# Two-layer hybrid linear-attention and differential-attention network with convolutional gated feed-forward

A Trainium2 kernel in Tile, and a series of changes to it. Each change is traced through the code, then its result is given.

Each of two layers runs projections, gated linear attention, differential attention with a relative bias (`phase_b`), the output projection (`c_blocks`) and a feed-forward part. TensorE multiplies operands split into a high and a low part, with weight units passing through the slots of `WH`/`WL` and a few rows of `MH`/`ML`. The first `NC` feed-forward blocks use `up_block` and `ffn_step`; the remaining ones use seven products per block in `Blocks`, and their results go through `YD` to the down projection. Deferred work sits in the queues `front`, `side` and `idle`, and is issued by `pump`, `need` and `drain`. Code order decides which value a reader gets, and the tracked dependencies between accesses supply the waits.

## The inputs

The reference program's inputs, by name, type and shape:

~~~text
x_prompt: float32 [1, 1024, 1024]
x_sample: float32 [1, 64, 1024]
cache_k: float32 [2, 1, 4, 256, 128]
cache_v: float32 [2, 1, 4, 256, 128]
state_gla: float32 [2, 1, 4, 64, 128]
state_conv: float32 [2, 1, 2, 5632]
t5_table: float32 [32, 4]
w_in: float32 [2, 1024, 3088]
w_gate_up: float32 [2, 16, 256]
b_gate_up: float32 [2, 256]
gla_norm: float32 [2, 128]
lam_params: float32 [2, 4, 64]
diff_norm: float32 [2, 128]
w_out: float32 [2, 1024, 1024]
ln_mix_pre: float32 [2, 1024]
ln_mix_post: float32 [2, 1024]
ln_ffn_pre: float32 [2, 1024]
ln_ffn_post: float32 [2, 1024]
w_ffn_up: float32 [2, 1024, 5632]
conv_w: float32 [2, 3, 5632]
conv_b: float32 [2, 5632]
w_ffn_down: float32 [2, 2816, 1024]
~~~

## The kernel

This version passes the check below. Parts that the changes do not touch are left out, as marked.

~~~python
import math
from collections import deque
from contextlib import ExitStack
import concourse.bass as bass
import concourse.tile as tile
from concourse import mybir
from concourse.masks import make_identity
from concourse._compat import with_exitstack
F32 = mybir.dt.float32
F32R = mybir.dt.float32r
U8 = mybir.dt.uint8
AF = mybir.ActivationFunctionType
ALU = mybir.AluOpType
AX = mybir.AxisListType
D = 1024
SEQ = 1024
DEC = 64
PAST = 256
T = SEQ + DEC
DEPTH = 2
FF = 2816
F2 = 2 * FF
NF = FF // 128
EPS = 1e-6
GROUPS = ((0, 384), (384, 384), (768, 320))
WSLOT = 1088
O_QG, O_KG, O_VG, O_RG, O_GD, O_QD, O_KD, O_VD = 0, 256, 512, 1024, 1536, 1552, 2064, 2576
NK = SEQ + PAST + DEC
BIG = 1.0e30
NC = 4
HT = T // 2
Q = HT // 2
NP = 7 * (NF - NC)
SKIPS = (0, 1)
CHUNKS = ((0, 4), (4, 8), (8, 12), (12, 15), (15, 18))
def t5_bucket(rel):
    n = abs(rel)
    base = 16 if rel > 0 else 0
    if n < 8:
        return base + n
    edges = (8, 12, 16, 23, 32, 46, 64, 91)
    return base + 7 + sum(1 for e in edges if n >= e)
@with_exitstack
def hybrid_kernel(ctx: ExitStack, tc: tile.TileContext,
                  x_prompt, x_sample, cache_k, cache_v, state_gla, state_conv, t5_table,
                  w_in, w_gate_up, b_gate_up, gla_norm, lam_params, diff_norm, w_out,
                  ln_mix_pre, ln_mix_post, ln_ffn_pre, ln_ffn_post,
                  w_ffn_up, conv_w, conv_b, w_ffn_down,
                  y_prompt, y_sample, k_prompt, v_prompt, gla_prompt, conv_prompt,
                  k_sample, v_sample, gla_sample, conv_sample):
    nc = tc.nc
    sb = ctx.enter_context(tc.tile_pool(name="sb", bufs=1))
    pp = ctx.enter_context(tc.tile_pool(name="pp", bufs=1, space=bass.MemoryType.PSUM))
    dr = ctx.enter_context(tc.tile_pool(name="dr", bufs=1, space=bass.MemoryType.DRAM))
    ctx.enter_context(tc.manual_schedule())
    XH = sb.tile([128, 8, T], F32R, name="XH")
    XL = sb.tile([128, 8, T], F32R, name="XL")
    MH = sb.tile([128, 4, T], F32R, name="MH")
    ML = sb.tile([128, 4, T], F32R, name="ML")
    WH = sb.tile([128, 4 * WSLOT], F32R, name="WH")
    WL = sb.tile([128, 4 * WSLOT], F32R, name="WL")
    RAW = sb.tile([128, 2 * WSLOT], F32, name="RAW")
    ACC = sb.tile([128, 8 * T], F32, name="ACC")
    IDR = sb.tile([128, 128], F32R, name="IDR")
    IDN = sb.tile([128, 128], F32, name="IDN")
    RB = sb.tile([128, T], F32, name="RB")
    SQ = sb.tile([128, T], F32, name="SQ")
    TMP = sb.tile([128, 3088], F32, name="TMP")
    OGT = sb.tile([128, 768], F32, name="OGT")
    MSK = sb.tile([128, 2, 128], U8, name="MSK")
    VC = sb.tile([128, DEPTH, 300], F32, name="VC")
    CO = sb.tile([128, 2, 2, 44], F32, name="CO")
    HALO = sb.tile([128, 8, 2], F32, name="HALO")
    ONE = sb.tile([128, 1], F32, name="ONE")
    EPC = sb.tile([128, 1], F32, name="EPC")
    NEGH = sb.tile([128, 4], F32, name="NEGH")
    RS = sb.tile([128, 9], F32, name="RS")
    SML = sb.tile([128, 64], F32, name="SML")
    LAM = sb.tile([128, DEPTH], F32, name="LAM")
    PS = pp.tile([128, 8, 512], F32, name="PS")
    XS = dr.tile([128, 8, T], F32, name="XS")
    QSd = dr.tile([4, 2, 128, T], F32, name="QSd")
    KSd = dr.tile([4, 2, 128, NK], F32, name="KSd")
    VSd = dr.tile([T, 512], F32, name="VSd")
    BNR = dr.tile([4, 129 * 383], F32, name="BNR")
    BND = dr.tile([4, 128, 512], F32, name="BND")
    YD = dr.tile([NF, 128, T], F32, name="YD")
    accv = ACC.rearrange("p (k t) -> p k t", k=8)
    psf = PS.rearrange("p b n -> p (b n)")
    clock = {"pe": 0.0, "dve": 0.0}
    def mm(out, lhsT, rhs, **kw):
        n = 1
        for d in rhs.shape[1:]:
            n *= d
        clock["pe"] += max(0.107, n / 2400.0) if rhs.dtype == F32R else max(0.214, n / 600.0)
        nc.tensor.matmul(out, lhsT, rhs, **kw)
    def flip(out, in_, idn):
        clock["pe"] += 0.109
        nc.tensor.transpose(out, in_, idn)
    act = nc.scalar.activation
    class Vector:
        def __getattr__(self, name):
            op = getattr(nc.vector, name)
            def run(out, *a, **kw):
                n = 1
                for d in (a[0] if name == "tensor_reduce" else out).shape[1:]:
                    n *= d
                clock["dve"] = max(clock["dve"], clock["pe"] - 2.0) + 0.07 + n / 960.0
                return op(out, *a, **kw)
            return run
    V = Vector()
    def f(ap):
        return ap.bitcast(F32)
    pend = []
    side = deque()
    ring = {"banks": (0, 1, 2), "i": 0}
    def bank():
        b = ring["banks"][ring["i"] % len(ring["banks"])]
        ring["i"] += 1
        return b
# ... lines 121 to 127 left out
    def flush():
        while pend:
            pend.pop(0)()
        low_parts()
    front = deque()
    idle = deque()
    def step(q, i=0):
# ... lines 135 to 142 left out
        return v if wait else None
    def pump(n=1, ahead=1.5):
        while front and clock["pe"] >= front[0][1]:
            step(front)
        while n and side and clock["pe"] >= side[0][1] and clock["dve"] < clock["pe"] + ahead:
            step(side)
            n -= 1
        for i, e in enumerate(idle):
            if clock["pe"] >= e[1]:
                step(idle, i)
                break
        low_parts()
    def beside(gen, q=None):
        (side if q is None else q).append([gen, 0.0, None])
    def soon(gen, key, more=0.0):
        front.append([gen, max(clock["pe"] + 1.0, clock["dve"] + 0.5) + more, key])
    done = set()
    def push(key):
        for i, e in enumerate(front):
            if e[2] == key:
                step(front, i)
                break
    def need(key):
        while key not in done:
            for i, e in enumerate(front):
                if e[2] == key:
                    step(front, i)
                    break
            else:
                wait = step(side)
                if wait:
                    need(wait)
    def drain():
        while front or side or idle:
            step(front or side or idle)
    units = []
    st = {"dma": 0, "prep": 0, "t32": 0, "spill": 0}
    def add_unit(dma, slot):
        units.append((dma, slot))
        return len(units) - 1
    def fm_unit(w, c0, slot):
        return add_unit(lambda raw: nc.sync.dma_start(
            raw[:, :1024].rearrange("p (k c) -> p k c", k=8),
            w[:, c0:c0 + 128].rearrange("(k p) c -> p k c", p=128)), slot)
# ... lines 187 to 199 left out
    def down_unit(w, r0, slot):
        return add_unit(lambda raw: nc.sync.dma_start(raw[:, :1024], w[r0:r0 + 128, :]), slot)
    def part_unit(w, ja, jb, m, slot):
        n = jb - ja
        units.append((lambda raw: nc.sync.dma_start(
# ... lines 205 to 207 left out
    def fetch(n):
        while st["dma"] <= min(n, len(units) - 1):
            u = st["dma"]
            units[u][0](RAW[:, (u % 2) * WSLOT:(u % 2 + 1) * WSLOT])
            st["dma"] += 1
# ... lines 213 to 220 left out
    def wsl(hl, u, a, n):
        s = units[u][1]
        if any(x[0] == u for x in lows):
            low_parts()
        if s >= 4:
            return (MH, ML)[hl][:, s - 4, a:a + n]
        return (WH, WL)[hl][:, s * WSLOT + a:s * WSLOT + a + n]
    def width(u):
        return units[u][2] if len(units[u]) > 2 else 1024
    def prep(u, a, b):
        fetch(u)
        low_parts()
        src = RAW[:, (u % 2) * WSLOT + a:(u % 2) * WSLOT + b]
        hi, lo = wsl(0, u, a, b - a), wsl(1, u, a, b - a)
        act(hi, src, AF.Copy)
        lows.append((u, lo, src, f(hi), b == width(u)))
    def want(n):
        n = min(n, len(units) - 1)
        while st["prep"] <= n:
            u = st["prep"]
            prep(u, st.pop("part", 0), width(u))
            st["prep"] += 1
            if u + 1 not in held:
                fetch(u + 1)
    def want_part(b):
        prep(st["prep"], 0, b)
        st["part"] = b
    PASSES = ((0, 0), (0, 1), (1, 0))
    def fm_block(u, g, rhs, evict, passes=PASSES, cut=8):
        t0, n = GROUPS[g]
        b = bank()
        i = 0
        for ks in (range(cut), range(cut, 8)):
            for w, hl in passes:
                for k in ks:
                    mm(PS[:, b, :n], wsl(w, u, k * 128, 128), rhs(k, hl, t0, n),
                       start=i == 0, stop=i == 23)
                    i += 1
        defer(lambda: evict(b))
    def tt(t):
        return t * 128 if t < 8 else T - 128
# ... lines 262 to 271 left out
    def xrhs(k, hl, t0, n):
        return (XH, XL)[hl][:, k, t0:t0 + n]
# ... lines 274 to 291 left out
    def vec_cols(l, which):
        s = SQ[:, l * 512:(l + 1) * 512].rearrange("p (a c) -> p a c", a=4)
        for a in which:
            n = 36 if a == 3 else 88
# ... lines 296 to 298 left out
    def cw(l, i, u):
        c = i * 44 + u
        return VC[:, l, c:c + 1]
    def cb(l, u):
        return VC[:, l, 132 + u:133 + u]
    def ln(l, i, k):
        return VC[:, l, 264 + i * 8 + k:265 + i * 8 + k]
    lay = []
    sl = {"n": 0}
    def nxt(k=1):
        v = sl["n"] % 4
        sl["n"] += k
        return v
    for l in range(DEPTH):
        L = {}
        W = w_in[l]
        L["base"] = sl["n"] % 4
        def kq(h, slots):
            L["kd", h] = fm_unit(W, O_KD + h * 128, slots[0])
            L["qd", h] = fm_unit(W, O_QD + h * 128, slots[1])
        kq(0, (nxt(), nxt()))
        kq(1, (nxt(), nxt()))
        kq(2, (4, 5))
        L["vg0"] = slab_units(W, O_VG, nxt(2), extra=O_GD)
        L["rg0"] = slab_units(W, O_RG, nxt(2))
        L["kg0"] = fm_unit(W, O_KG, nxt())
        L["qg0"] = fm_unit(W, O_QG, nxt())
        L["vd0"] = slab_units(W, O_VD, nxt(2))
        L["vg1"] = slab_units(W, O_VG + 256, nxt(2))
        L["rg1"] = slab_units(W, O_RG + 256, nxt(2))
        L["kg1"] = fm_unit(W, O_KG + 128, nxt())
        L["qg1"] = fm_unit(W, O_QG + 128, nxt())
        L["vd1"] = slab_units(W, O_VD + 256, nxt(2))
        kq(3, (nxt(), nxt()))
        L["wo"] = [(m, fm_unit(w_out[l], m * 128, nxt())) for m in (0, 1, 2, 3, 4, 5, 6, 7, 0, 1, 2, 3, 4, 5, 6, 7)]
        for j in range(NC):
            a, b = (6, 7) if j == 2 else (nxt(), nxt())
            L["up", j] = fm_unit(w_ffn_up[l], j * 128, a)
            fm_unit(w_ffn_up[l], FF + j * 128, b)
        L["prod"] = [nxt() for _ in range(NP)]
        for c, (ja, jb) in enumerate(CHUNKS):
            for m in range(8):
                L["dnc", c, m] = part_unit(w_ffn_down[l], ja, jb, m, nxt())
            nxt(c in SKIPS)
        held.update((L["dnc", 0, 0], L["dnc", 0, 1]))
        for j in range(18, NF):
            L["dn", j] = down_unit(w_ffn_down[l], j * 128, nxt())
        held.add(L["wo"][1][1])
        lay.append(L)
    def ssum(g, b):
        for j in range(3):
            t0 = tt(3 * g + j)
            mm(PS[:, b, j:j + 1], SQ[:, t0:t0 + 128], ONE, start=True, stop=True)
    def rstd(g, b, dst):
        act(dst, PS[:, b, 0:3], AF.Identity, scale=1.0 / D, bias=EPC)
        nc.gpsimd.tensor_tensor(dst, dst, NEGH[:, 0:3], ALU.pow)
    def bcast(g, b, src):
        for j in range(3):
# ... lines 357 to 359 left out
        if g < 2:
            act(RB[:, t0:t0 + n], PS[:, b, :n], AF.Copy)
        else:
            act(RB[:, t0:t0 + 256], PS[:, b, :256], AF.Copy)
            act(RB[:, SEQ:T], PS[:, b, 320:384], AF.Copy)
    def residual(g):
        t0, n = GROUPS[g]
        nc.sync.dma_start(f(XH[:, :, t0:t0 + n]), XS[:, :, t0:t0 + n])
    def acc_norm(g):
        c = SML[:, 3 * (g % 2):3 * (g % 2) + 3]
        ssum(g, 5)
        rstd(g, 5, c)
        yield 1.6
        bcast(g, 6, c)
        done.add(("acc", g))
        yield
    def chain(l, g, which, tag):
        t0, n = GROUPS[g]
        sqb = TMP[:, 2316:3084].rearrange("p (r t) -> p r t", r=2)
        nl, nw = (l, 2) if which == 1 else (l + 1, 0)
        rb = RB[:, t0:t0 + n]
        sq = SQ[:, t0:t0 + n]
        while ("acc", g) not in done:
            yield "acc", g
        done.remove(("acc", g))
        def a(k):
            return accv[:, k, t0:t0 + n]
# ... lines 387 to 398 left out
        if which == 1:
# ... lines 400 to 411 left out
            while (tag, "rs", g) not in done:
                yield tag, "rs", g
            def low(k):
                x = XH[:, k, t0:t0 + n]
                V.tensor_tensor(XL[:, k, t0:t0 + n], a(k), f(x), ALU.subtract)
# ... lines 417 to 455 left out
        def x_half(i, b):
            turn(f(XH), i, b)
            act(stages[i], PS[:, b], AF.Copy)
# ... lines 459 to 494 left out
    XST = ACC[:, 0:4096].rearrange("p (r c) -> p r c", r=4)
    XWT = ACC[:, 4096:6144].rearrange("p (r c) -> p r c", r=2)
    XTT = ACC[:, 6144:8192].rearrange("p (r c) -> p r c", r=2)
# ... lines 498 to 555 left out
    def lam_cols():
        ORW = TMP[0:1, 2562:2690]
# ... lines 558 to 577 left out
    TB = sb.tile([128, 128], F32, name="TB")
# ... lines 579 to 586 left out
    E = [ACC[:, i * T:(i + 1) * T] for i in range(3)]
    GV = ACC[:, 3264:5568].rearrange("p (t c) -> p t c", t=9)
    GR = ACC[:, 5568:7872].rearrange("p (t c) -> p t c", t=9)
    SR = ACC[:, 7872:8384].rearrange("p (r c) -> p r c", r=4)
    KE = ACC[:, 8384:8640].rearrange("p (r c) -> p r c", r=2)
    GDT = SQ
    T32 = TMP[:, 0:768].rearrange("p (r c) -> p r c", r=2)
    KOUT = TMP[:, 768:1152]
    ASB = TMP[:, 1152:1664].rearrange("p (r h c) -> p r h c", r=2, h=2)
    VEV = TMP[:, 1664:2176].rearrange("p (r c) -> p r c", r=2)
    SPB = TMP[:, 1664:2432]
    OG = OGT.rearrange("p (r c) -> p r c", r=3)
    GDS = TMP[:, 3072:3088]
    WGU = TMP[0:16, 2720:2848]
    SST = TMP[:, 2720:2848]
    SQJ = TMP[:, 2848:2976]
    DECC = TMP[:, 2976:2993]
    GL = TMP[:, 2993:3010]
# ... lines 605 to 644 left out
        def bk(t, i):
            return 4 + 2 * (t % 2) + i
# ... lines 647 to 729 left out
        def ev(b):
            act(GV[:, t], PS[:, b, 0:256], AF.Copy, scale=RS[:, t:t + 1])
            if p == 0:
                act(GDS, PS[:, b, 256:272], AF.Copy, scale=RS[:, t:t + 1])
# ... lines 734 to 740 left out
        def ev(b):
            act(GR[:, t], PS[:, b, 0:256], AF.Copy, scale=RS[:, t:t + 1])
# ... lines 743 to 745 left out
        def ev(b):
            for i in (1, 2):
                e = E[i][:, t0:t0 + n]
                V.tensor_tensor(e, PS[:, b, :n], e, ALU.mult)
# ... lines 750 to 752 left out
        def ev(b):
            e = E[0][:, t0:t0 + n]
            V.scalar_tensor_tensor(e, PS[:, b, :n], 0.125, e, ALU.mult, ALU.mult)
# ... lines 756 to 767 left out
    def next_t32(n):
        st["t32"] += 1
        return T32[:, st["t32"] % 2, :n]
    def ev_qd(l, h, g):
        t0, n = GROUPS[g]
        def ev(b):
            x = next_t32(n)
            V.scalar_tensor_tensor(x, PS[:, b, :n], -0.125, RB[:, t0:t0 + n], ALU.mult, ALU.mult)
            split_out(x, n, [(0, n, QSd[h, :, :, t0:t0 + n])], h == 3)
# ... lines 777 to 779 left out
        def ev(b):
            x = next_t32(n)
            V.tensor_tensor(x, PS[:, b, :n], RB[:, t0:t0 + n], ALU.mult)
            cols = [(0, n, t0)] if g < 2 else [(0, 256, t0), (256, 64, SEQ + PAST)]
            split_out(x, n, [(a, w, KSd[h, :, :, c:c + w]) for a, w, c in cols], h == 3)
            def kout():
                b2 = bank()
                for j in range(3):
                    w = 64 if 3 * g + j == 8 else 128
                    flip(PS[:w, b2, j * 128:(j + 1) * 128], x[:, j * 128:j * 128 + w], IDN)
                if g < 2:
                    act(KOUT, PS[:, b2, 0:384], AF.Copy)
                    nc.scalar.dma_start(k_prompt[l, 0, h, t0:t0 + 384].rearrange("(a p) c -> p a c", p=128),
                                      KOUT.rearrange("p (a c) -> p a c", a=3))
                else:
                    act(KOUT[:, 0:256], PS[:, b2, 0:256], AF.Copy)
                    act(KOUT[0:64, 256:384], PS[0:64, b2, 256:384], AF.Copy)
                    nc.gpsimd.dma_start(k_prompt[l, 0, h, t0:t0 + 256].rearrange("(a p) c -> p a c", p=128),
                                      KOUT[:, 0:256].rearrange("p (a c) -> p a c", a=2))
                    nc.gpsimd.dma_start(k_sample[l, 0, h], KOUT[0:64, 256:384])
            later.append(kout)
# ... lines 801 to 807 left out
    def cache_prep(l):
        c = TMP[:, 1664:2176].rearrange("p (h a c) -> p h a c", h=2, a=2)
        def load(h):
            nc.sync.dma_start(c[:, h % 2], cache_k[l, 0, h].rearrange("(a p) c -> p a c", p=128))
        load(0)
# ... lines 813 to 822 left out
        def ev(b):
            x = VEV[:, t % 2]
            act(x, PS[:, b, 0:256], AF.Copy, scale=RS[:, t:t + 1])
            x3 = x.rearrange("p (h c) -> p h c", h=2)
            if t < 8:
                nc.sync.dma_start(v_prompt[l, 0, 2 * s:2 * s + 2, t * 128:(t + 1) * 128].rearrange("h t c -> t h c"), x3)
                nc.sync.dma_start(VSd[t * 128:(t + 1) * 128, s * 256:(s + 1) * 256], x)
            else:
                nc.sync.dma_start(v_sample[l, 0, 2 * s:2 * s + 2].rearrange("h t c -> t h c"), x3[64:])
                nc.sync.dma_start(VSd[SEQ:T, s * 256:(s + 1) * 256], x[64:])
# ... lines 833 to 853 left out
    def kcols(k, k0, n):
        return k[0][:, k0:k0 + n] if k0 < SEQ else k[1][:, k0 - SEQ:k0 - SEQ + n]
    VB = ACC[:, 0:2816].rearrange("p (r t c) -> p r t c", r=2, t=11)
    P0 = ACC[:, 2816:5888].rearrange("p (r c) -> p r c", r=3)
    P1 = ACC[:, 5888:7936].rearrange("p (r c) -> p r c", r=2)
    AT = TMP[:, 0:2048].rearrange("p (r c) -> p r c", r=2)
    OD = TMP[:, 2048:2560].rearrange("p (r c) -> p r c", r=4)
    OSQ = TMP[:, 2560:2688]
# ... lines 862 to 884 left out
    C_STEPS = (0, 1, 1, 1, 1)
    PERMS = ((8, 2, 3, 4, 6, 5, 7, 1, 0),) * 3 + ((2, 1, 0, 4, 6, 5, 7, 3, 8),)
    WANTS = (27, 27)
    def phase_b(l, wo, head_hook, after=lambda: None):
        items = [(h, i) for h in range(4) for i in PERMS[h]]
        half = []
        for h, i in items:
            small_k = i < 4 or i == 8
            half.append(sum(1 for x in half if x is not None) % 2 ^ 1 if small_k else None)
        def geom(j):
            h, i = items[j]
            if i == 8:
                return 64, 320, SEQ, 0, [(0, SEQ, 128, None), (128, SEQ + 128, 192, 0)]
            K = (i + 1) * 128
            w = K if K <= 256 else 224
            far = K - w
            n0 = far if far <= 288 else min(512, far - (256 if far > 512 else 0))
            base = 512 - n0 if far > 288 else 0
            pieces = [(base, 0, n0, None)] if far else []
            if far > n0:
                pieces.append((512, n0, far - n0, None))
            pieces.append((base + far, far, w, 256 - w))
            return 128, K, i * 128, base, pieces
        def sview(j, m):
            rows, K, q0, base, pieces = geom(j)
            o = m * 1024 + base + 512 * (half[j] or 0)
            return psf[:rows, o:o + K]
        def S(j, m):
            h, i = items[j]
            rows, K, q0, base, pieces = geom(j)
            q, kh, kl, bn = stacks(l, h)
            lq = q[m][:, q0:q0 + rows]
# ... lines 917 to 924 left out
        def small(j, a, n=1):
            o = 16 + (j % 6) * 8 + a
            return SML[:geom(j)[0], o:o + n]
        def MIN(j, m):
            V.tensor_reduce(small(j, m), sview(j, m), AX.X, ALU.min)
        def EXP(j, m):
            rows, K = geom(j)[:2]
            dst = (P0[:rows, j % 3, :K], P1[:rows, j % 2, :K])[m]
            act(dst, sview(j, m), AF.Exp, bias=small(j, m), scale=-1.0, accum_out=small(j, 2 + m))
        def C1(j):
            V.reciprocal(small(j, 4, 2), small(j, 2, 2))
        def C2(j):
            V.tensor_scalar(small(j, 6), small(j, 2), small(j, 5), LAM[:geom(j)[0], l:l + 1], ALU.mult, ALU.mult)
# ... lines 938 to 941 left out
        def TR(j):
            rows, K = geom(j)[:2]
            for k0 in range(0, K, 128):
                w = min(128, K - k0)
                flip(PS[:w, 4 + (half[j] or k0 // 512), k0 % 512:k0 % 512 + rows], P0[:rows, j % 3, k0:k0 + w], IDN[:rows, :rows])
        def EV(j):
# ... lines 948 to 967 left out
        def O1(j):
            rows = geom(j)[0]
            act(OD[:rows, j % 4], PS[:rows, 6 + j % 2, 0:128], AF.Copy, scale=small(j, 4))
        def O2(j):
            rows = geom(j)[0]
            act(OSQ[:rows], OD[:rows, j % 4], AF.Square, accum_out=small(j, 7))
# ... lines 974 to 980 left out
        def OT(j):
            rows = geom(j)[0]
            flip(PS[:, 6 + j % 2, 128:128 + rows], OD[:rows, j % 4], IDN[:rows, :rows])
# ... lines 984 to 992 left out
        N = len(items)
# ... lines 994 to 1011 left out
    EX = TMP[:, 0:772].rearrange("p (r c) -> p r c", r=2)
# ... lines 1013 to 1020 left out
    def sq_add(src, g, first):
        t0, n = GROUPS[g]
        sq = SQ[:, t0:t0 + n]
        if first:
            act(sq, src, AF.Square)
# ... lines 1026 to 1032 left out
    def ev_wo(m, g, first, last):
        t0, n = GROUPS[g]
        def ev(b):
            act(accv[:, m, t0:t0 + n], PS[:, b, :n], AF.Copy)
            sq_add(PS[:, b, :n], g, first)
            if last:
                sq_flush()
        return ev
    CV = TMP[:, 772:2316].rearrange("p (r c) -> p r c", r=4)
    fl = {"q": [], "n": 0}
    def ffn_step(l, new):
        q = fl["q"]
        q.insert(0, new)
        mid = q[1] if len(q) > 1 else None
        del q[3:]
        tail = []
        if new is not None:
            b, j, s, g = new["b"], new["j"], new["s"], new["g"]
            t0, n = GROUPS[g]
            u = j + s * NF
            fl["n"] += 1
            e = EX[:, fl["n"] % 2]
            hal = HALO[:, 2 * (j % 4) + s]
            if g == 0:
                V.memset(e[:, 0:2], 0.0)
            else:
                V.tensor_copy(e[:, 0:2], hal)
            if g < 2:
                act(e[:, 2:2 + n], PS[:, b, :n], AF.Copy)
                tail.append((hal, e[:, n:n + 2]))
                w = n
            else:
                V.tensor_copy(e[:, 258:260], VC[:, l, 176 + u:176 + u + 45:44])
                act(e[:, 2:258], PS[:, b, :256], AF.Copy)
                act(e[:, 260:324], PS[:, b, 256:320], AF.Copy)
                tail.append((CO[:, 0, :, u], e[:, 256:258]))
                tail.append((CO[:, 1, :, u], e[:, 322:324]))
                w = 322
            c = CV[:, fl["n"] % 4, 0:w]
            act(c, e[:, 0:w], AF.Identity, bias=cb(l, u), scale=cw(l, 0, u))
            new.update(e=e, c=c, w=w, u=u, t0=t0, n=n)
        if mid is not None:
            e, c, w, u = mid["e"], mid["c"], mid["w"], mid["u"]
            V.scalar_tensor_tensor(c, e[:, 1:1 + w], cw(l, 1, u), c, ALU.mult, ALU.add)
        for a in tail:
            V.tensor_copy(*a)
        if mid is not None:
            V.scalar_tensor_tensor(c, e[:, 2:2 + w], cw(l, 2, u), c, ALU.mult, ALU.add)
            if mid["s"] == 0:
                act(c, c, AF.Gelu_apprx_tanh)
            else:
                y, n, g = q[2]["c"], mid["n"], mid["g"]
                if g < 2:
                    V.tensor_tensor(y[:, :n], y[:, :n], c, ALU.mult)
                else:
                    V.tensor_tensor(y[:, :256], y[:, :256], c[:, :256], ALU.mult)
                    V.tensor_tensor(y[:, 256:320], y[:, 258:322], c[:, 258:322], ALU.mult)
                nc.gpsimd.dma_start(YD[mid["j"], :, mid["t0"]:mid["t0"] + n], y[:, :n])
    def fresh(l):
        for k in range(4):
            b11, b12 = accv[:, k, :HT], accv[:, k, HT:]
            b21, b22 = accv[:, k + 4, :HT], accv[:, k + 4, HT:]
            V.tensor_tensor(b11, b12, b11, ALU.subtract)
            act(MH[:, k, :HT], b11, AF.Copy)
            yield
            V.tensor_tensor(b12, b22, b12, ALU.subtract)
            V.tensor_tensor(b22, b22, b11, ALU.subtract)
            act(MH[:, k, HT:], b22, AF.Copy)
            yield
            V.tensor_tensor(ML[:, k, :HT], b11, f(MH[:, k, :HT]), ALU.subtract)
            V.tensor_tensor(b21, b21, b22, ALU.subtract)
            yield
            V.tensor_tensor(ML[:, k, HT:], b22, f(MH[:, k, HT:]), ALU.subtract)
            yield
        done.add(("fresh", l))
        yield
    T3 = WH.rearrange("p (a k t) -> p a k t", a=2, k=4)
    def late_split(i):
        k = i % 4
        if i < 4:
            src, hi, lo = accv[:, k, HT:], T3[:, 0, k], T3[:, 1, k]
        else:
            src, hi, lo = accv[:, k + 4, :HT], XH[:, k, HT:], XL[:, k, HT:]
        act(hi, src, AF.Copy)
        return lambda: V.tensor_tensor(lo, src, f(hi), ALU.subtract)
    SG = [accv[:, 0:4, i * 128:(i + 1) * 128] for i in range(4)]
    EB = (ACC[:, 4340:5432], ACC[:, 5432:6524])
    CB = (ACC[:, 6524:7614], ACC[:, 7614:8704])
    P1S, U4S, U2S = OGT[:, 0:HT], TMP[:, 2316:2316 + HT], TMP[:, 0:HT]
    def two(ap):
        return ap.rearrange("p (s t) -> p s t", s=2)
    class Blocks:
        def __init__(self, l):
            self.l = l
            self.n = NF - NC
            self.slots = lay[l]["prod"]
            self.lows = {}
        def start(self):
            self.off = ring["banks"][(ring["i"] - 1) % 6] // 2 + 1
        def bank(self, p):
            return (p + self.off) % 4 * 2
        def raw(self, n):
            if (self.n - n) % 2:
                return RB[:, :1024], SQ[:, :1024]
            return RAW[:, :1024], RAW[:, WSLOT:WSLOT + 1024]
        def load(self, n):
            if n < self.n:
                for s, r in enumerate(self.raw(n)):
                    c0 = s * FF + (NC + n) * 128
                    nc.sync.dma_start(r.rearrange("p (k c) -> p k c", k=8),
                                      w_ffn_up[self.l][:, c0:c0 + 128].rearrange("(k p) c -> p k c", p=128))
        def part(self, p):
            s = self.slots[p] * WSLOT
            return [WL[:, s + i * 512:s + i * 512 + 512] for i in range(2)]
        def prep(self, p):
            n, i = divmod(p, 7)
            if n >= self.n:
                return
            a, b = [r.rearrange("p (k c) -> p k c", k=8) for r in self.raw(n)]
            a11, a12, a21, a22 = a[:, :4], a[:, 4:], b[:, :4], b[:, 4:]
            s1, s2, s4, s3 = SG
            src = (a11, s2, s1, s4, s3, a12, a22)[i]
            if i == 1:
                V.tensor_tensor(s1, a21, a22, ALU.add)
                V.tensor_tensor(s2, s1, a11, ALU.subtract)
            if i == 3:
                V.tensor_tensor(s4, a12, s2, ALU.subtract)
            if i == 4:
                V.tensor_tensor(s3, a11, a21, ALU.subtract)
            hi, lo = [x.rearrange("p (k c) -> p k c", k=4) for x in self.part(p)]
            act(hi, src, AF.Copy)
            self.lows[p] = (lo, src, f(hi))
        def low(self, p):
            if p in self.lows:
                V.tensor_tensor(*self.lows.pop(p), ALU.subtract)
        def rhs(self, i, k, hl, s):
            X, M = (XH, XL)[hl], (MH, ML)[hl]
            c = slice(s * Q, s * Q + Q)
            d = slice(HT + s * Q, HT + s * Q + Q)
            return (X[:, k, c], M[:, k, d], M[:, k, c], X[:, k + 4, d], T3[:, hl, k, c], X[:, k + 4, c], X[:, k, d])[i]
        def mms(self, p):
# ... lines 1174 to 1202 left out
        def evict(self, p):
            if p < 0:
                return
            n, i = divmod(p, 7)
            b = self.bank(p)
            out = PS[:, b:b + 2, :Q]
            if i == 0:
                act(two(P1S), out, AF.Copy)
            elif i == 1:
                V.tensor_tensor(two(U2S), out, two(P1S), ALU.add)
            elif i == 2:
                V.tensor_tensor(two(U4S), out, two(U2S), ALU.add)
            elif i == 3:
                self.second(0, b, U4S)
            elif i == 4:
                self.second(1, b, U4S)
                V.tensor_tensor(two(U2S), out, two(U2S), ALU.add)
            else:
                s = i - 5
                V.tensor_tensor(two(EB[s][:, 2:2 + HT]), out, two((P1S, U2S)[s]), ALU.add)
                self.ends(s, n)
        def conv(self, p):
            n, i = divmod(p, 7)
            if i == 6 and n < self.n:
                self.tap(0, 0, n)
            n -= 1
            if n < 0 or i > 4:
                return
            if i == 0:
                self.tap(1, 0, n)
                self.tap(0, 1, n)
            elif i == 1:
                self.tap(0, 2, n)
            elif i == 2:
                act(CB[0], CB[0], AF.Gelu_apprx_tanh)
                self.tap(1, 1, n)
            elif i == 3:
                self.tap(1, 2, n)
            else:
                y, c = CB
                V.tensor_tensor(y[:, :SEQ], y[:, :SEQ], c[:, :SEQ], ALU.mult)
                V.tensor_tensor(y[:, SEQ:T], y[:, SEQ + 2:T + 2], c[:, SEQ + 2:T + 2], ALU.mult)
                nc.gpsimd.dma_start(YD[NC + n], y[:, :T])
    def y_home(j):
        c = next((i for i, (ja, jb) in enumerate(CHUNKS) if ja <= j < jb), 5)
        r = j - (CHUNKS + ((18, NF),))[c][0]
        return ((MH, ML, r), (XH, XL, r), (XH, XL, 4 + r), (MH, ML, r), (XH, XL, r), (MH, ML, r))[c]
    def like(ap, src):
        return two(ap) if len(src.shape) > 2 else ap
    def y_load(j, dst):
        nc.sync.dma_start(dst, like(YD[j], dst))
    def y_high(j, src):
        h, _, r = y_home(j)
        act(like(h[:, r], src), src, AF.Copy)
    def y_low(j, src):
        h, lo, r = y_home(j)
        V.tensor_tensor(like(lo[:, r], src), src, f(like(h[:, r], src)), ALU.subtract)
    def y_both(j, src):
        y_high(j, src)
        y_low(j, src)
    def ev_dn(first, last, m, g):
        t0, n = GROUPS[g]
        def ev(b):
            a = accv[:, m, t0:t0 + n]
            if first:
                act(a, PS[:, b, :n], AF.Copy)
            else:
                V.tensor_tensor(a, PS[:, b, :n], a, ALU.add)
            if last:
                sq_add(a, g, m == 0)
                if m == 7:
                    sq_flush()
                if l + 1 == DEPTH:
                    act(a, a, AF.Copy, scale=ln(l, 3, m))
        return ev
    def part_mms(b, c, m, g):
        t0, n = GROUPS[g]
        ja, jb = CHUNKS[c]
        u = L["dnc", c, m]
        i = 0
        for j in (0, 2, 1, 3) if c == 0 else range(ja, jb):
            h, lo, r = y_home(j)
            for w, hl in PASSES:
                mm(PS[:, b, :n], wsl(w, u, (j - ja) * 128, 128), (h, lo)[hl][:, r, t0:t0 + n],
                   start=i == 0, stop=i == 3 * (jb - ja) - 1)
                i += 1
    def dn_mms(b, fs, m, g, first, last):
        t0, n = GROUPS[g]
        tot = len(fs) * 3
        i = 0
        for jj in fs:
            for w, hl in ((0, 0), (0, 1), (1, 0)):
                mm(PS[:, b, :n], wsl(w, L["dn", jj], m * 128, 128), (MH, ML)[hl][:, jj - 18, t0:t0 + n],
                   start=first and i == 0, stop=last and i == tot - 1)
                i += 1
    def conv_out(l):
        yield 6.0
        for i in range(4):
            flip(PS[0:44, 6, i * 128:(i + 1) * 128], CO[:, i // 2, i % 2], IDN)
        o = TMP[0:44, 772:1284]
        V.tensor_copy(o, PS[0:44, 6])
        for s, dst in ((0, conv_prompt), (1, conv_sample)):
            nc.sync.dma_start(dst[l, 0].rearrange("r (a p) -> a r p", p=128),
                              o[:, s * 256:s * 256 + 256].rearrange("a (r p) -> a r p", r=2))
        yield
    V.memset(RS, 1.0)
    starts = [start_tile(t) for t in range(9)]
    nc.scalar.dma_start(SQ[0:8, 384:512], ln_mix_pre[0].rearrange("(a p) -> a p", p=128))
    def ln_first():
        flip(PS[:, 3, :8], SQ[0:8, 384:512], IDN[:8, :8])
        V.tensor_copy(VC[:, 0, 264:272], PS[:, 3, :8])
    def vec_first():
        vec_loads(0)
        nc.sync.dma_start(TB, t5_table.rearrange("b h -> (b h)").partition_broadcast(128))
    START = "l12f013fw2110w223b05w4bw0bbww4363vb5b5744b65668b7bV7b7b88b8bsb"
# ... lines 1318 to 1323 left out
    for l in range(DEPTH):
        L = lay[l]
# ... lines 1326 to 1331 left out
            def ev(b):
                if l:
                    need((tag, "rs", g))
                elif h == 0 and kind == "kd":
                    bcast(g, 3, RS[:, 3 * g:3 * g + 3])
                e(b)
# ... lines 1338 to 1407 left out
        def vd_block(s, t):
            tm_block(L["vd%d" % s], t, 256, ev_vd(l, s, t))
# ... lines 1410 to 1443 left out
        for t in range(9):
            vd_block(1, t)
            if t in (2, 6):
                want(L["kd", 3] + (t > 2))
            pump()
        load_q(l, 0)
        load_k(l, 0, ((0, 0),))
        load_k(l, 0, ((0, 1),), (1,))
        for kind in ("kd", "qd"):
            for g in range(3):
                if kind == "qd" and g == 2:
                    drain()
                kq_block(kind, 3, g)
                if kind == "qd" and g == 0:
                    load_k(l, 0, ((0, 1), (1, 0)), (0,))
                if kind == "qd" and g == 1:
                    need(("gla", l, 1, 10))
                    load_v(l, 0)
                pump()
        load_k(l, 0, ((1, 0), (1, 1)), (1,))
        load_k(l, 0, ((1, 1),), (0,))
# ... lines 1465 to 1480 left out
        def c_blocks():
            ring["banks"] = (0, 1, 2, 3, 4, 7)
            for g in range(3):
                residual(g)
            for n, (g, i, w) in enumerate(plan):
                m, u = L["wo"][i]
                if w:
                    want(wo[0] + w)
                fm_block(u, g, wo_rhs, ev_wo(m, g, n % 8 == 0, n % 8 == 7))
                yield
                pump(3)
                if n % 8 == 7:
                    flush()
                    soon(acc_norm(g), ("acc", g))
                    beside(chain(l, g, 1, tag))
        tag = ("C", l)
        blocks = c_blocks()
        steps = iter(C_STEPS)
        def c_start():
            for _ in range(next(steps, 0)):
                next(blocks)
        phase_b(l, wo, hook, c_start)
        for _ in blocks:
            pass
        def up_block(j, s, g):
            need((tag, "x", g))
            fm_block(L["up", j] + s, g, xrhs, lambda b: ffn_step(l, {"b": b, "j": j, "s": s, "g": g}))
        u0 = L["up", 0]
        for g in range(3):
            for i, j in enumerate((0, 1, 2) if g < 2 else (2, 0, 1)):
                for s in range(2):
                    up_block(j, s, g)
                    if g == 0 and i < 2:
                        want(u0 + 2 * i + 2 + s)
                    if g == 2 and i == 1:
                        want(u0 + 6 + s)
                    if (g, i, s) == (2, 0, 0):
                        beside(fresh(l))
                    pump(3)
        blk = Blocks(l)
        for g in range(3):
            for s in range(2):
                up_block(3, s, g)
                if (g, s) == (0, 0):
                    blk.load(0)
                elif (g, s) == (1, 1):
                    blk.prep(0)
                elif (g, s) == (2, 0):
                    need(("fresh", l))
                    drain()
                    blk.low(0)
                    blk.prep(1)
                pump(3)
        blk.low(1)
        blk.start()
        for p in range(NP):
            n, i = divmod(p, 7)
            blk.mms(p)
            if p == 0:
                flush()
                blk.load(1)
                blk.prep(2)
                blk.low(2)
            elif p < 3:
                ffn_step(l, None)
            if p == 4:
                for e in EB:
                    V.memset(e[:, 0:2], 0.0)
            blk.evict(p - 1)
            blk.prep(p + 3)
            blk.conv(p)
            if p < 4:
                lows2 = [late_split(2 * p), late_split(2 * p + 1)]
                for x in lows2:
                    x()
            blk.low(p + 3)
            if i == 4:
                blk.load(n + 2)
            if n == blk.n - 1:
                d0 = L["dnc", 0, 0]
                ys = (TMP[:, HT:HT + T], two(RB), accv[:, 0:2, HT:], two(SQ))
                if i == 0:
                    held.difference_update((d0, d0 + 1))
                    fetch(d0 + 1)
                    for j in (0, 2):
                        y_load(j, ys[j])
                elif i == 3:
                    y_both(0, ys[0])
                elif i == 4:
                    y_load(1, ys[1])
                    y_load(3, ys[3])
                    y_both(2, ys[2])
                elif i == 5:
                    want(d0)
                    y_both(1, ys[1])
                elif i == 6:
                    want(d0 + 1)
                    y_both(3, ys[3])
        ring["i"] = (2, 4, 0, 0)[blk.bank(NP - 1) // 2]
        left = [lambda: (blk.evict(NP - 1), blk.conv(NP))]
        left += [lambda p=p: blk.conv(p) for p in range(NP + 1, NP + 5)]
        for c, (ja, jb) in enumerate(CHUNKS):
            nx = range(*CHUNKS[c + 1]) if c + 1 < len(CHUNKS) else range(18, NF)
            for m in range(8):
                for g in range(3):
                    b = bank()
                    part_mms(b, c, m, g)
# ... lines 1588 to 1590 left out
                    if g == 0:
                        want(L["dnc", c, m] + 2)
                    for i, j in enumerate(nx):
                        buf = (RB, SQ)[i % 2]
                        at = (m, g) == (i + 2 if i < 2 else i + 3, 0), (m, g) == (i + 2 if i < 2 else i + 3, 1)
                        if at[0]:
                            y_high(j, buf)
                        if at[1]:
                            y_low(j, buf)
                            if i < 2 and i + 2 < len(nx):
                                y_load(nx[i + 2], buf)
                        if i < 2 and (m, g) == (0, 2):
                            y_load(j, buf)
        for g in range(3):
            residual(g)
        n = L["dn", 18]
        flush()
        want(n + 3)
        beside(conv_out(l), idle)
        for g in range(3):
            ahead = range(6) if g == 0 else ()
            bs = {m: bank() for m in ahead}
            for m in ahead:
                dn_mms(bs[m], (18, 19), m, g, True, False)
                pump()
            for m in range(8):
                if m in bs:
# ... lines 1618 to 1639 left out
_INS = ['x_prompt', 'x_sample', 'cache_k', 'cache_v', 'state_gla', 'state_conv', 't5_table', 'w_in', 'w_gate_up', 'b_gate_up', 'gla_norm', 'lam_params', 'diff_norm', 'w_out', 'ln_mix_pre', 'ln_mix_post', 'ln_ffn_pre', 'ln_ffn_post', 'w_ffn_up', 'conv_w', 'conv_b', 'w_ffn_down']
_OUTS = [((1, 1024, 1024), 'float32'), ((1, 64, 1024), 'float32'),
# ... lines 1642 to 1645 left out
def kernel(**inputs):
# ... lines 1647 to 1653 left out
    for name in _INS:
        a = _np.ascontiguousarray(inputs[name])
        arrays[f"in_{name}_dram"] = a
        args.append(nc.dram_tensor(f"in_{name}_dram", a.shape, _mybir.dt.from_np(a.dtype), kind="ExternalInput").ap())
    for i, (shape, dtype) in enumerate(_OUTS):
        dt = _mybir.dt.from_np(_np.dtype(dtype))
        args.append(nc.dram_tensor(f"out_{i}_dram", shape, dt, kind="ExternalOutput").ap())
# ... lines 1661 to 1665 left out
~~~

## The check

Each version is built for the chip and then run in the instruction-level simulator with its race detector on. The run must end, and the outputs must be finite and agree with the reference within bounds. A version can fail by a data race (a PSUM bank conflict among them), a semaphore race, a deadlock, NaN or inf, wrong values, a read of memory that it has not written, or a refusal by the build. The simulator fills memory that was never written with NaN and refuses most reads of bytes that still belong to an earlier tile. Tile gives a tile its slot at its first write; tiles of one tag take their slots in the order in which the code first writes them, while other ready work may be reordered; a deadlock over slots is found when the kernel is built.

## Change 1, to the kernel above

~~~diff
--- before.py
+++ after.py
@@ -896,10 +896,10 @@
             if i == 8:
                 return 64, 320, SEQ, 0, [(0, SEQ, 128, None), (128, SEQ + 128, 192, 0)]
             K = (i + 1) * 128
-            w = K if K <= 256 else 224
+            w = min(256, K)
             far = K - w
-            n0 = far if far <= 288 else min(512, far - (256 if far > 512 else 0))
-            base = 512 - n0 if far > 288 else 0
+            n0 = far if far <= 256 else min(512, far - (256 if far > 512 else 0))
+            base = 512 - n0 if far > 256 else 0
             pieces = [(base, 0, n0, None)] if far else []
             if far > n0:
                 pieces.append((512, n0, far - n0, None))
~~~

The change widens the biased near block of a score row in `geom` to `min(256, K)` columns and moves the thresholds for `n0` and `base` from 288 to 256. Two things are to be checked: whether the pieces for every `i` cover `K` columns contiguously from `base` with none crossing a PSUM bank, and whether the offset `256 - w` still selects the bias columns matching each near block.

`K = (i + 1) * 128` runs from 128 to 1024, and a matmul output must stay inside one bank of 512 fp32 columns (the Trainium skill, "PSUM — Partial Sum Buffer"). For `i` 0 and 1 `far` is 0 and one piece covers `K`. The others, as start+length, are: `i` 2: 0+128, 128+256; `i` 3: 0+256, 256+256; `i` 4: 128+384, 512+256; `i` 5: 0+512, 512+256; `i` 6: 128+384, 512+256, 768+256; `i` 7: 0+512, 512+256, 768+256. Each list runs without a gap from `base` to `base + K`, and none crosses column 512. The `small_k` items keep `base` 0 and at most 512 columns, so the `half` shift leaves them in one bank.

A 256-column near block starts at key `q0` − 128 and takes bias column 0. That is the pairing of `i` 1; `i` 0 takes columns from 128 for key `q0`, and the fixed list of `i` 8 agrees. The nearest far key lies 129 positions back, and `t5_bucket` is constant from 91, so every `None` piece stays in one bucket.

Verdict: it passes the check.

Result: the version passed the check.

## Change 2, to the kernel above

~~~diff
--- before.py
+++ after.py
@@ -1280,7 +1280,7 @@
         ja, jb = CHUNKS[c]
         u = L["dnc", c, m]
         i = 0
-        for j in (0, 2, 1, 3) if c == 0 else range(ja, jb):
+        for j in range(ja, jb):
             h, lo, r = y_home(j)
             for w, hl in PASSES:
                 mm(PS[:, b, :n], wsl(w, u, (j - ja) * 128, 128), (h, lo)[hl][:, r, t0:t0 + n],
@@ -1488,7 +1488,7 @@
                     want(wo[0] + w)
                 fm_block(u, g, wo_rhs, ev_wo(m, g, n % 8 == 0, n % 8 == 7))
                 yield
-                pump(3)
+                pump()
                 if n % 8 == 7:
                     flush()
                     soon(acc_norm(g), ("acc", g))
~~~

The change makes `part_mms` visit the first chunk's rows in ascending order and lets `c_blocks` call `pump()` with one side step instead of three. Two things are to be checked: whether work left longer in `side`, `chain` included, still runs before `XH`, `XL`, `RB`, `SQ` or `TMP` is read or overwritten, and whether each `MH`/`ML` row is written before `part_mms` reads it.

`side` is served from its head, and `chain(l, g, 1, tag)` joins it once per group. `up_block` opens with `need((tag, "x", g))`, whose loop steps `side`, or a matching `front` entry, until the key is in `done`; its matmuls read `XH` and `XL` after that. Meanwhile `ffn_step` writes `EX` and `CV`, `TMP` columns 0 to 2316, below the chain's `sqb` at 2316:3084. `fresh(l)`, which rewrites `ACC`, queues behind the chains. `blk.n` is 18, so `raw(0)` is `RAW`; `RB` and `SQ` are refilled first by `blk.load(1)`, after `drain()` has emptied all three queues. `U4S` at `TMP` 2316 and `late_split` into `XH` also follow it. Fewer side steps per pump outrun nothing.

For `j` 0 to 3 `y_home` gives row `j` of `MH`/`ML`. `y_both` writes rows 0, 2, 1, 3 at `i` 3, 4, 5, 6 of the last block, all ahead of the loop over `CHUNKS`. The slice `(j - ja) * 128` travels with `j`, and `i` counts the same 12 matmuls for start and stop, so only the order of a sum changes.

Verdict: it passes the check.

Result: the version passed the check.

## Change 3, on top of change 1

~~~diff
--- before.py
+++ after.py
@@ -27,11 +27,11 @@
 O_QG, O_KG, O_VG, O_RG, O_GD, O_QD, O_KD, O_VD = 0, 256, 512, 1024, 1536, 1552, 2064, 2576
 NK = SEQ + PAST + DEC
 BIG = 1.0e30
-NC = 4
+NC = 3
 HT = T // 2
 Q = HT // 2
 NP = 7 * (NF - NC)
-SKIPS = (0, 1)
+SKIPS = (0, 1, 2)
 CHUNKS = ((0, 4), (4, 8), (8, 12), (12, 15), (15, 18))
 def t5_bucket(rel):
     n = abs(rel)
@@ -70,7 +70,7 @@
     MSK = sb.tile([128, 2, 128], U8, name="MSK")
     VC = sb.tile([128, DEPTH, 300], F32, name="VC")
     CO = sb.tile([128, 2, 2, 44], F32, name="CO")
-    HALO = sb.tile([128, 8, 2], F32, name="HALO")
+    HALO = sb.tile([128, 4, 2], F32, name="HALO")
     ONE = sb.tile([128, 1], F32, name="ONE")
     EPC = sb.tile([128, 1], F32, name="EPC")
     NEGH = sb.tile([128, 4], F32, name="NEGH")
@@ -332,9 +332,8 @@
         kq(3, (nxt(), nxt()))
         L["wo"] = [(m, fm_unit(w_out[l], m * 128, nxt())) for m in (0, 1, 2, 3, 4, 5, 6, 7, 0, 1, 2, 3, 4, 5, 6, 7)]
         for j in range(NC):
-            a, b = (6, 7) if j == 2 else (nxt(), nxt())
-            L["up", j] = fm_unit(w_ffn_up[l], j * 128, a)
-            fm_unit(w_ffn_up[l], FF + j * 128, b)
+            L["up", j] = fm_unit(w_ffn_up[l], j * 128, nxt())
+            fm_unit(w_ffn_up[l], FF + j * 128, nxt())
         L["prod"] = [nxt() for _ in range(NP)]
         for c, (ja, jb) in enumerate(CHUNKS):
             for m in range(8):
@@ -1052,7 +1051,7 @@
             u = j + s * NF
             fl["n"] += 1
             e = EX[:, fl["n"] % 2]
-            hal = HALO[:, 2 * (j % 4) + s]
+            hal = HALO[:, 2 * (j % 2) + s]
             if g == 0:
                 V.memset(e[:, 0:2], 0.0)
             else:
@@ -1132,7 +1131,7 @@
         def bank(self, p):
             return (p + self.off) % 4 * 2
         def raw(self, n):
-            if (self.n - n) % 2:
+            if n % 2 == 0:
                 return RB[:, :1024], SQ[:, :1024]
             return RAW[:, :1024], RAW[:, WSLOT:WSLOT + 1024]
         def load(self, n):
@@ -1280,7 +1279,7 @@
         ja, jb = CHUNKS[c]
         u = L["dnc", c, m]
         i = 0
-        for j in (0, 2, 1, 3) if c == 0 else range(ja, jb):
+        for j in range(ja, jb):
             h, lo, r = y_home(j)
             for w, hl in PASSES:
                 mm(PS[:, b, :n], wsl(w, u, (j - ja) * 128, 128), (h, lo)[hl][:, r, t0:t0 + n],
@@ -1488,7 +1487,7 @@
                     want(wo[0] + w)
                 fm_block(u, g, wo_rhs, ev_wo(m, g, n % 8 == 0, n % 8 == 7))
                 yield
-                pump(3)
+                pump()
                 if n % 8 == 7:
                     flush()
                     soon(acc_norm(g), ("acc", g))
@@ -1505,32 +1504,35 @@
         def up_block(j, s, g):
             need((tag, "x", g))
             fm_block(L["up", j] + s, g, xrhs, lambda b: ffn_step(l, {"b": b, "j": j, "s": s, "g": g}))
-        u0 = L["up", 0]
         for g in range(3):
-            for i, j in enumerate((0, 1, 2) if g < 2 else (2, 0, 1)):
+            for j in range(2):
                 for s in range(2):
                     up_block(j, s, g)
-                    if g == 0 and i < 2:
-                        want(u0 + 2 * i + 2 + s)
-                    if g == 2 and i == 1:
-                        want(u0 + 6 + s)
-                    if (g, i, s) == (2, 0, 0):
+                    if g == 0 and j == 0:
+                        want(L["up", 1] + s)
+                    if g == 2 and s + 2 * j in (1, 2):
+                        want(L["up", 1] + 1 + s + 2 * j)
+                    if (g, j, s) == (2, 0, 0):
                         beside(fresh(l))
-                    pump(3)
+                    pump(2)
         blk = Blocks(l)
-        for g in range(3):
-            for s in range(2):
-                up_block(3, s, g)
-                if (g, s) == (0, 0):
-                    blk.load(0)
-                elif (g, s) == (1, 1):
-                    blk.prep(0)
-                elif (g, s) == (2, 0):
-                    need(("fresh", l))
-                    drain()
-                    blk.low(0)
-                    blk.prep(1)
-                pump(3)
+        for j in range(2, NC):
+            for g in range(3):
+                for s in range(2):
+                    up_block(j, s, g)
+                    if j + 1 < NC:
+                        if g == 0:
+                            want(L["up", j] + 2 + s)
+                    elif (g, s) == (0, 0):
+                        blk.load(0)
+                    elif (g, s) == (1, 1):
+                        blk.prep(0)
+                    elif (g, s) == (2, 0):
+                        need(("fresh", l))
+                        drain()
+                        blk.low(0)
+                        blk.prep(1)
+                    pump(2)
         blk.low(1)
         blk.start()
         for p in range(NP):
@@ -1558,24 +1560,28 @@
                 blk.load(n + 2)
             if n == blk.n - 1:
                 d0 = L["dnc", 0, 0]
-                ys = (TMP[:, HT:HT + T], two(RB), accv[:, 0:2, HT:], two(SQ))
+                ys = TMP[:, 544:544 + T]
                 if i == 0:
+                    y_load(0, ys)
+                elif i == 3:
+                    y_high(0, ys)
+                    y_low(0, ys)
+                    y_load(3, ys)
+                elif i == 4:
+                    y_load(1, RB)
+                    y_load(2, SQ)
                     held.difference_update((d0, d0 + 1))
                     fetch(d0 + 1)
-                    for j in (0, 2):
-                        y_load(j, ys[j])
-                elif i == 3:
-                    y_both(0, ys[0])
-                elif i == 4:
-                    y_load(1, ys[1])
-                    y_load(3, ys[3])
-                    y_both(2, ys[2])
                 elif i == 5:
                     want(d0)
-                    y_both(1, ys[1])
+                    y_high(1, RB)
+                    y_low(1, RB)
                 elif i == 6:
                     want(d0 + 1)
-                    y_both(3, ys[3])
+                    y_high(2, SQ)
+                    y_low(2, SQ)
+                    y_high(3, ys)
+                    y_low(3, ys)
         ring["i"] = (2, 4, 0, 0)[blk.bank(NP - 1) // 2]
         left = [lambda: (blk.evict(NP - 1), blk.conv(NP))]
         left += [lambda p=p: blk.conv(p) for p in range(NP + 1, NP + 5)]
~~~

The change lowers `NC` to three, halves `HALO`, and reworks the up-projection loop, weight slots, `raw` buffers, y staging and pumping to match. Two things are to be checked: whether `RB` and `SQ` hold nothing that `chain` still reads when `blk.load(0)` fills them, and whether each `HALO` entry, indexed by `j % 2`, keeps its block's columns until that block's next group reads them.

The first loop takes `j` 0 and 1 through all three groups, so `need((tag, "x", g))` has returned for every group before `blk.load(0)`, which follows `up_block(2, 0, 0)`. That key releases matmuls on `XH` and `XL`, the values for which `chain` uses `rb` and `sq`. `fresh(l)`, queued behind it, touches only `ACC`, `MH` and `ML`. `RB` and `SQ` are therefore free, and block 1 goes to `RAW` after `flush()`.

While `j` 0 and 1 alternate, they own `HALO` entries 0, 1 and 2, 3. `j` 2 runs alone afterwards, begins with the memset at `g == 0`, and reads only entries it wrote one group earlier.

The weight units of `j` 0, 1, 2 take slots 2, 3, 0, 1, 2, 3. Those of `j` 2 are prepared after `up_block(0, 1, 2)` and `up_block(1, 0, 2)`, when `j` 0 has no matmul left. None lies in `MH`/`ML`, so `fresh` destroys no weights. Rows 0 to 3 are staged by `i == 6` of the last block, before `part_mms` reads them in ascending order.

Verdict: it passes the check.

Result: the version passed the check.

## Change 4, to the kernel above

~~~diff
--- before.py
+++ after.py
@@ -1052,7 +1052,7 @@
             u = j + s * NF
             fl["n"] += 1
             e = EX[:, fl["n"] % 2]
-            hal = HALO[:, 2 * (j % 4) + s]
+            hal = HALO[:, 2 * (j % 2) + s]
             if g == 0:
                 V.memset(e[:, 0:2], 0.0)
             else:
~~~

The change indexes `HALO` in `ffn_step` by `j % 2` instead of `j % 4`, so four of its eight entries are used. Two things are to be checked: whether the entry read into `e[:, 0:2]` was last written by the same `j` and `s` in the preceding group, and whether blocks of `j` equal to 3 find their entry untouched by other blocks between groups.

`NC` is 4, and the first up-projection loop visits `j` in the order 0, 1, 2 for `g` 0 and 1, then 2, 0, 1 for `g` 2. With `2 * (j % 2) + s`, `j` 0 and `j` 2 share entries 0 and 1. In group 0 `j` 0 stores its last two columns through `tail.append((hal, e[:, n:n + 2]))`, and `j` 2 then stores its own over them. In group 1 `j` 0 copies `hal` into `e[:, 0:2]` and gets the columns of `j` 2. It then stores its group 1 tail, which `j` 2 reads in place of its own group 0 tail. In group 2 `j` 2 comes first and finds its own tail, but `j` 0 again reads that of `j` 2.

Entries 2 and 3 stay sound: `j` 3 has its own loop after `j` 1 is finished, starting from the memset.

The three-tap convolution uses `e[:, 0:2]` for the first two columns of a group. Blocks 0 and 2 therefore go wrong at tokens 384 and 385, block 0 also at 768 and 769, and the error is carried into the prompt outputs.

Verdict: it gives wrong values.

Result: the version gave wrong values.

~~~text
output 0 (1, 1024, 1024): relative error 2.690e-02 (under 2e-2 is asked for); farthest at (0, 384, 719): -0.6281625628471375 for -9.5567626953125
output 1 (1, 64, 1024): relative error 5.002e-06 (under 2e-2 is asked for); farthest at (0, 38, 757): 3.9802627563476562 for 3.9803762435913086
output 2 (2, 1, 4, 1024, 128): relative error 1.251e-02 (under 2e-2 is asked for); farthest at (1, 0, 3, 384, 54): 2.0496933460235596 for 0.8675609827041626
output 3 (2, 1, 4, 1024, 128): relative error 1.277e-02 (under 2e-2 is asked for); farthest at (1, 0, 0, 385, 97): -0.6679431796073914 for 0.5053257346153259
output 4 (2, 1, 4, 64, 128): relative error 4.512e-06 (under 2e-2 is asked for); farthest at (1, 0, 0, 37, 108): -5.15545654296875 for -5.155298709869385
[cut]
~~~

## Change 5, on top of change 1

~~~diff
--- before.py
+++ after.py
@@ -332,9 +332,8 @@
         kq(3, (nxt(), nxt()))
         L["wo"] = [(m, fm_unit(w_out[l], m * 128, nxt())) for m in (0, 1, 2, 3, 4, 5, 6, 7, 0, 1, 2, 3, 4, 5, 6, 7)]
         for j in range(NC):
-            a, b = (6, 7) if j == 2 else (nxt(), nxt())
-            L["up", j] = fm_unit(w_ffn_up[l], j * 128, a)
-            fm_unit(w_ffn_up[l], FF + j * 128, b)
+            L["up", j] = fm_unit(w_ffn_up[l], j * 128, nxt())
+            fm_unit(w_ffn_up[l], FF + j * 128, nxt())
         L["prod"] = [nxt() for _ in range(NP)]
         for c, (ja, jb) in enumerate(CHUNKS):
             for m in range(8):
~~~

The change gives every up-projection unit its slot from `nxt()`, where the units of `j == 2` previously used slots 6 and 7 in `MH`/`ML`. Two things are to be checked: whether the `WH`/`WL` slots of `L["up", 0]` stay intact until its last group's matmuls have read them, and whether each later slot, shifted by two from `L["prod"]` on, is free when written.

In layer 0, 38 `nxt` steps precede the up-projection, so the units of `j` 0 take slots 2 and 3, those of `j` 1 slots 0 and 1, and those of `j` 2 now 2 and 3 again. At `g == 0`, `want(u0 + 2 * i + 2 + s)` with `i` 1 reaches `u0 + 4` and `u0 + 5`, the units of `j` 2. `prep` issues `act(hi, src, AF.Copy)` into slots 2 and 3 there. `up_block(0, s, 1)` comes later; `wsl` goes by slot number and hands it the weights of `j` 2. `st["prep"]` only rises, so `j` 0 is never prepared again, and groups 1 and 2 of block 0 are computed from the wrong columns of `w_ffn_up`.

A second overwrite follows at `g == 2`: `want(u0 + 6 + s)` puts `j` 3 in slots 0 and 1 before `up_block(1, s, 2)` reads `j` 1 there.

`L["prod"]` starts at slot 2. `blk.prep(0)` and `blk.prep(1)` fill slots 2 and 3 after `up_block(2, s, 2)`, and part 2 follows the last up block, so those slots are free. The up-projection alone corrupts `YD` and the convolution state.

Verdict: it gives wrong values.

Result: the version gave wrong values.

~~~text
output 0 (1, 1024, 1024): relative error 3.769e-01 (under 2e-2 is asked for); farthest at (0, 967, 701): -3.4358015060424805 for -16.504854202270508
output 1 (1, 64, 1024): relative error 5.470e-01 (under 2e-2 is asked for); farthest at (0, 28, 627): 8.746657371520996 for -4.6475677490234375
output 2 (2, 1, 4, 1024, 128): relative error 1.910e-01 (under 2e-2 is asked for); farthest at (1, 0, 3, 965, 94): -0.804450511932373 for 1.2880218029022217
output 3 (2, 1, 4, 1024, 128): relative error 1.922e-01 (under 2e-2 is asked for); farthest at (1, 0, 0, 1018, 94): -1.116543173789978 for 1.0661081075668335
output 4 (2, 1, 4, 64, 128): relative error 4.004e-01 (under 2e-2 is asked for); farthest at (1, 0, 0, 34, 22): 8.82833194732666 for -0.6754586100578308
[cut]
~~~

## Change 6, on top of change 1

~~~diff
--- before.py
+++ after.py
@@ -332,9 +332,8 @@
         kq(3, (nxt(), nxt()))
         L["wo"] = [(m, fm_unit(w_out[l], m * 128, nxt())) for m in (0, 1, 2, 3, 4, 5, 6, 7, 0, 1, 2, 3, 4, 5, 6, 7)]
         for j in range(NC):
-            a, b = (6, 7) if j == 2 else (nxt(), nxt())
-            L["up", j] = fm_unit(w_ffn_up[l], j * 128, a)
-            fm_unit(w_ffn_up[l], FF + j * 128, b)
+            L["up", j] = fm_unit(w_ffn_up[l], j * 128, nxt())
+            fm_unit(w_ffn_up[l], FF + j * 128, nxt())
         L["prod"] = [nxt() for _ in range(NP)]
         for c, (ja, jb) in enumerate(CHUNKS):
             for m in range(8):
@@ -1280,7 +1279,7 @@
         ja, jb = CHUNKS[c]
         u = L["dnc", c, m]
         i = 0
-        for j in (0, 2, 1, 3) if c == 0 else range(ja, jb):
+        for j in range(ja, jb):
             h, lo, r = y_home(j)
             for w, hl in PASSES:
                 mm(PS[:, b, :n], wsl(w, u, (j - ja) * 128, 128), (h, lo)[hl][:, r, t0:t0 + n],
~~~

The change takes all up-projection slots from `nxt()` instead of placing `j == 2` in slots 6 and 7, and makes `part_mms` read the first chunk in ascending order. Two things are to be checked: whether the `WH`/`WL` slots of `L["up", 0]` stay intact until its last group's matmuls, and whether each `MH`/`ML` row is written by `y_both` before `part_mms` reads it.

`fm_unit` receives its slot from `nxt()`, which cycles through four. The eight up-projection units of layer 0 start at count 38: slots 2, 3 for `j` 0, then 0, 1, then 2, 3 for `j` 2, then 0, 1. The first loop goes group by group, so `j` 0 is needed again at `g` 1 and `g` 2. After `up_block(1, 0, 0)` and `up_block(1, 1, 0)`, however, `want` reaches `u0 + 4` and `u0 + 5`, and `prep` writes the weights of `j` 2 over slots 2 and 3. In group 1 `wsl` returns those columns for `L["up", 0]`, and nothing reloads the unit. Block 0 is wrong from token 384 on. In group 2 `j` 1 suffers the same from `want(u0 + 6 + s)`, issued later, before `up_block(1, s, 2)`.

The staging rows hold. `y_both` writes rows 0, 2, 1, 3 at `i` 3 to 6 of the last block, before the loop over `CHUNKS`, and each weight slice follows its `j`, so ascending order only reorders a sum.

The damaged products pass through the gated convolution into `YD`, and from there into both token streams.

Verdict: it gives wrong values.

Result: the version gave wrong values.

~~~text
output 0 (1, 1024, 1024): relative error 3.769e-01 (under 2e-2 is asked for); farthest at (0, 967, 701): -3.4357991218566895 for -16.504854202270508
output 1 (1, 64, 1024): relative error 5.470e-01 (under 2e-2 is asked for); farthest at (0, 28, 627): 8.74665641784668 for -4.6475677490234375
output 2 (2, 1, 4, 1024, 128): relative error 1.910e-01 (under 2e-2 is asked for); farthest at (1, 0, 3, 965, 94): -0.804450511932373 for 1.2880218029022217
output 3 (2, 1, 4, 1024, 128): relative error 1.922e-01 (under 2e-2 is asked for); farthest at (1, 0, 0, 1018, 94): -1.116543173789978 for 1.0661081075668335
output 4 (2, 1, 4, 64, 128): relative error 4.004e-01 (under 2e-2 is asked for); farthest at (1, 0, 0, 34, 22): 8.828330993652344 for -0.6754586100578308
[cut]
~~~
